# A change to a kernel

A Trainium2 kernel in raw Bass. Each change is traced through the code before it is run; then its result is given, and at the end why.

## The inputs

From the reference program:

~~~python
D_MODEL = 2048
BATCH = 1
SEQ = 256
DEPTH = 1
DEC_BATCH = 1
DEC_SEQ = 64
PAST_LEN = 128
CHUNK = 64
WINDOW = 128
WIN_CHUNKS = WINDOW // CHUNK
HEAD_DIM = 64
ATTN_WIDTH = D_MODEL // 2
N_Q_HEADS = ATTN_WIDTH // HEAD_DIM
N_KV_HEADS = N_Q_HEADS // 4
GQA_GROUP = N_Q_HEADS // N_KV_HEADS
KV_WIDTH = N_KV_HEADS * HEAD_DIM
POOL_WINDOWS = (2, 4, 8, 16)
N_POOL_GROUPS = len(POOL_WINDOWS)
POOL_WIDTH = D_MODEL - ATTN_WIDTH
POOL_GROUP_WIDTH = POOL_WIDTH // N_POOL_GROUPS
POOL_HIST = max(POOL_WINDOWS) - 1
D_FF = 4 * D_MODEL
PLE_DIM = 256
IN_WIDTH = ATTN_WIDTH + 2 * KV_WIDTH + POOL_WIDTH + 2 * D_MODEL
NORM_EPS = 1e-6
MASK_VALUE = -1e30
kernel_name = "chunk_causal_swa_sink_pool_hybrid_step"
_drawn_inputs = setup_inputs
def setup_inputs(seed: int = 0) -> dict:
    key = jax.random.key(seed)
    ks = jax.random.split(key, 24)
    nrm = lambda k, shape, s=1.0: (jax.random.normal(k, shape, jnp.float32) * s)
    gain = lambda k, shape: 1.0 + 0.1 * jax.random.normal(k, shape, jnp.float32)
    return {
        'x_prompt': nrm(ks[0], (BATCH, SEQ, D_MODEL)),
        'x_sample': nrm(ks[1], (DEC_BATCH, DEC_SEQ, D_MODEL)),
        'cache_k': nrm(ks[2], (DEPTH, DEC_BATCH, WINDOW, N_KV_HEADS, HEAD_DIM)),
        'cache_v': nrm(ks[3], (DEPTH, DEC_BATCH, WINDOW, N_KV_HEADS, HEAD_DIM)),
        'state_pool': nrm(ks[4], (DEPTH, DEC_BATCH, POOL_HIST, POOL_WIDTH)),
        'p_prompt': nrm(ks[5], (DEPTH, BATCH, SEQ, PLE_DIM)),
        'p_sample': nrm(ks[6], (DEPTH, DEC_BATCH, DEC_SEQ, PLE_DIM)),
        'g_mix': gain(ks[7], (DEPTH, D_MODEL)),
        'w_in': nrm(ks[8], (DEPTH, D_MODEL, IN_WIDTH), D_MODEL ** -0.5),
        'attn_sinks': nrm(ks[9], (DEPTH, N_Q_HEADS), 0.5),
        'w_branch_a': nrm(ks[10], (DEPTH, ATTN_WIDTH, D_MODEL), ATTN_WIDTH ** -0.5),
        'pool_group_w': nrm(ks[11], (DEPTH, N_POOL_GROUPS, POOL_GROUP_WIDTH, POOL_GROUP_WIDTH), POOL_GROUP_WIDTH ** -0.5),
        'pool_scale': gain(ks[12], (DEPTH, POOL_WIDTH)),
        'w_branch_b': nrm(ks[13], (DEPTH, POOL_WIDTH, D_MODEL), POOL_WIDTH ** -0.5),
        'w_out': nrm(ks[14], (DEPTH, D_MODEL, D_MODEL), D_MODEL ** -0.5),
        'g_mlp': gain(ks[15], (DEPTH, D_MODEL)),
        'w_up': nrm(ks[16], (DEPTH, D_MODEL, D_FF), D_MODEL ** -0.5),
        'w_down': nrm(ks[17], (DEPTH, D_FF, D_MODEL), D_FF ** -0.5),
        'g_ple': gain(ks[18], (DEPTH, D_MODEL)),
        'w_ple_gate': nrm(ks[19], (DEPTH, D_MODEL, D_MODEL), D_MODEL ** -0.5),
        'w_ple_proj': nrm(ks[20], (DEPTH, PLE_DIM, D_MODEL), PLE_DIM ** -0.5),
        'g_ple_post': gain(ks[21], (DEPTH, D_MODEL)),
        'g_final': gain(ks[22], (D_MODEL,)),
    }
def setup_inputs(seed=0):
    import zlib
    import numpy as np
    out = dict(_drawn_inputs(seed))
    spreads = {}
    factors = {'attn_sinks': 8.0, 'g_ple': 4.642}
    for name, (base, spread) in spreads.items():
        noise = np.random.default_rng([zlib.crc32(name.encode()), seed]).standard_normal(out[name].shape)
        drawn = base * np.exp(spread * noise) if base else spread * noise
        out[name] = __import__('jax').numpy.asarray(drawn.astype(out[name].dtype))
    for name, factor in factors.items():
        out[name] = (out[name] * factor).astype(out[name].dtype)
    return out
~~~

## The kernel

This version passes the check below. Parts that the changes do not touch are left out, as marked.

~~~python
from contextlib import ExitStack, contextmanager
import concourse.bass as bass
from concourse import mybir
ALU = mybir.AluOpType
ACT = mybir.ActivationFunctionType
AX = mybir.AxisListType
F32 = mybir.dt.float32
F32R = mybir.dt.float32r
P = 128
D = 2048
SEQ, DEC = 256, 64
T = DEC + SEQ
CHUNK = 64
HD = 64
NH, NKV = 16, 4
FF = 4 * D
PLE = 256
POOL_W = (16, 8, 4, 2)
HIST = max(POOL_W) - 1
EPS = 1e-6
MASK = -1e30
KD = D // P
KA = KD // 2
KP = PLE // P
NPAIR = NKV * HD // P
QPP = KA // NPAIR
FB = 4
KF = FF // P // FB
TILES = 16
UNIT = TILES * P
HALF = UNIT // 2
RAW = 4
SPLIT = 4
BANKS = 4
AHEAD = 2
SPLIT_AFTER = (6, 12)
U_KV = 0
U_Q = U_KV + 2 * NPAIR
U_U = U_Q + KA
U_POOL = U_U + KA
U_MIX = U_POOL + 1
MIX = 6
U_OUT = U_MIX + KA * MIX
U_P0 = U_OUT + KD
U_MLP = U_P0 + 1
U_P1 = U_MLP + (FB - 1) * 2 * KF
U_LAST = U_P1 + 1
U_GATE = U_LAST + 2 * KF
UNITS = U_GATE + KD
C_U = U_U
C_POOL = U_POOL
C_MIX = C_POOL + KA
C_OUT = C_MIX + KA * 8
C_P0 = C_OUT + KD
C_MLP = C_P0 + KD // 2
C_P1 = C_MLP + (FB - 1) * 2 * KF
C_LAST = C_P1 + KD // 2
C_GATE = C_LAST + 2 * KF
assert RAW == 4 and not any(c % BANKS for c in (C_U, C_POOL, C_MIX, C_OUT, C_P0, C_MLP, C_P1, C_LAST, C_GATE))
KX = 3 * CHUNK + SEQ
NB = T // CHUNK
KEYS = 2 * CHUNK
def window(b):
    return 0 if b == 0 else CHUNK * (b + 1)
PL = 2 * HIST + T
PL_S, PL_P = HIST, 2 * HIST + DEC
GROUPS = [(b, p) for p in range(NPAIR) for b in range(NB)]
NG = len(GROUPS)
STEPS = NG + 3
U_STEP = U_Q + QPP
assert U_STEP + STEPS - 1 == U_POOL
DOUBLINGS = [POOL_W[c * P * len(POOL_W) // (KA * P)].bit_length() - 1 for c in range(KA)]
DOUBLED = [sum(DOUBLINGS[:c + 1]) for c in range(KA)]
@contextmanager
def fours(eng, first, end):
    with eng.Fori(0, (end - first) // 4, 1) as k:
        yield k * 4 + first
LAST_BLOCKS = (0, P, T - P)
LAST_NEW = (0, P, 2 * P)
NL = len(LAST_BLOCKS)
Y_PARTS = ((0, 1), (1, 3), (3, 6), (6, 11), (11, KD))
BUSY = (4 * P, 4 * P, 4 * P, 2 * P, 2 * P, 2 * P, T // 2, T // 2, T, T, T, T)
def small_ready(eng, used, full, u, n, o):
    if o % 4 == 3:
        eng.wait_ge(used, 2 * u + o // 4 + 1)
    else:
        eng.wait_ge(full, 6 * n + 3 * (o // 4) + o % 4 + 1)
def encoder_step(nc, x, cache_k, cache_v, hist, p_in, weights, gains, post_scale, sinks, alibi,
                 inv_count, ident_in, y, kv_prompt, kv_sample, pool_out):
    ctx = ExitStack()
    with ctx:
        def sb(name, cols, dt=F32, on=ctx):
            return on.enter_context(nc.sbuf_tensor(name, [P, cols], dt))
        def psum(name):
            return ctx.enter_context(nc.psum_tensor(name, [P, 512], F32))
        def sem(name):
            return ctx.enter_context(nc.semaphore(name))
        raw = sb("raw", RAW * UNIT)
        w_hi = sb("w_hi", SPLIT * HALF, F32R)
        w_lo = sb("w_lo", SPLIT * HALF, F32R)
        xa_hi, xa_lo = sb("xa_hi", KD * T, F32R), sb("xa_lo", KD * T, F32R)
        h = sb("h", KD * T)
        kx = h[:, KA * T:KA * T + NPAIR * KX]
        vx = h[:, KA * T + NPAIR * KX:KA * T + 2 * NPAIR * KX]
        with ExitStack() as early:
            d_hi, d_lo = sb("d_hi", KA * T, F32R, early), sb("d_lo", KA * T, F32R, early)
            vt = sb("vt", NB * NPAIR * P, F32, early)
            bias = sb("bias", KA * KEYS, F32, early)
            prob = sb("prob", 3 * QPP * KEYS, F32, early)
            prob_t = sb("prob_t", 2 * QPP * P, F32, early)
            odd_sum = prob_t[:, 0:T]
            mx, neg, rs, es, rec = (sb(n, NG * QPP, F32, early) for n in ("mx", "neg", "rs", "es", "rec"))
        xb_hi, xb_lo = sb("xb_hi", KD * T, F32R), sb("xb_lo", KD * T, F32R)
        with ExitStack() as early:
            a_hi, a_lo = sb("a_hi", KA * T, F32R, early), sb("a_lo", KA * T, F32R, early)
            with ExitStack() as earlier:
                q = sb("q", KA * T, F32, earlier)
# ... lines 118 to 134 left out
        tv = sb("tv", 2 * T)
        sq = sb("sq", 2 * T)
        sumsq, esum = sb("sumsq", T), sb("esum", T)
        r = sb("r", T)
        ones, ident = sb("ones", P), sb("ident", P)
        g_all = sb("g_all", 5 * KD)
        G_MIX, G_MLP, G_PLE, G_POST, G_FIN = range(5)
        pscale = sb("pscale", KA)
        sink, sink_in = sb("sink", KA), sb("sink_in", 2 * KA)
        def gain(g, c):
            return g_all[:, bass.ds(g * KD + c, 1)]
        def tt(c):
            return bass.ds(c * T, T)
        def duo(t, parity):
            return t[:, parity * T:(parity + 1) * T]
        def x_square(c):
            return duo(tv if c & 2 else sq, c % 2)
        acc = [psum(f"acc{i}") for i in range(BANKS)]
        sm_ps = ctx.enter_context(nc.psum_tensor("sm_ps", [P, 2 * 512], F32))
        s_ps, m_ps = sm_ps[:, 0:512], sm_ps[:, 512:1024]
        scores = (s_ps, m_ps)
        t_ps, o_ps = psum("t_ps"), psum("o_ps")
        sums = (m_ps, s_ps)
        raw_in = [sem(f"raw_in{i}") for i in range(RAW)]
        hi_done = sem("hi_done")
        lo_done = sem("lo_done")
        used = sem("used")
        full = sem("full")
        taken = sem("taken")
        first_in = [sem(f"first_in{u}") for u in range(AHEAD)]
        x_in = [sem(f"x_in{i}") for i in range(4)]
        gains_in, const_in = sem("gains_in"), sem("const_in")
        kv_cache = sem("kv_cache")
        h_in = sem("h_in")
        p_loaded = sem("p_loaded")
        out_small = sem("out_small")
        y_out = sem("y_out")
        fill = sem("fill")
        xh, xl = sem("xh"), sem("xl")
        xs = sem("xs")
        xadd, xodd = sem("xadd"), sem("xodd")
        n_mm = sem("n_mm")
        n_var = sem("n_var")
        n_first = sem("n_first")
        n_std = sem("n_std")
        n_r = sem("n_r")
        v_tr, v_copy = sem("v_tr"), sem("v_copy")
        sink_done = sem("sink_done")
        line_a = sem("line_a")
        line_s = sem("line_s")
        dbl = sem("dbl")
        p_d = sem("p_d")
        ph, pl = sem("ph"), sem("pl")
        bh = sem("bh")
        at_qk = sem("at_qk")
        at_s = sem("at_s")
        at_c = sem("at_c")
# ... lines 192 to 195 left out
        at_t, at_tc = sem("at_t"), sem("at_tc")
        at_o = sem("at_o")
        at_h, at_l = sem("at_h"), sem("at_l")
        ms = sem("ms")
        mv = sem("mv")
# ... lines 201 to 212 left out
        CONSTS = 16 * (8 + 4 * NPAIR)
        block = ctx.enter_context(nc.Block())
        @block.sync
        def _(sp):
            def load(u, slot):
                nc.sync.dma_start(raw[:, slot * UNIT:(slot + 1) * UNIT],
                                  weights[bass.ds(u * P, P), :]).then_inc(raw_in[slot], 16)
            def load_half(u, half, done):
                cols = half * HALF
                nc.sync.dma_start(raw[:, u * UNIT + cols:u * UNIT + cols + HALF],
                                  weights[u * P:(u + 1) * P, cols:cols + HALF]).then_inc(done, 16)
            def load_x(i):
                part = slice(i * 4 * T, (i + 1) * 4 * T)
                nc.sync.dma_start(h[:, part], x[:, part]).then_inc(x_in[i], 16)
# ... lines 227 to 236 left out
            for dst, src in ((pscale, post_scale), (icnt, inv_count), (ident, ident_in), (hst, hist)):
                nc.sync.dma_start(dst[:, :], src).then_inc(const_in, 16)
            load(3, 3)
            for n in range(4 * NPAIR):
# ... lines 241 to 248 left out
            for n in range(4):
                side, odd = divmod(n, 2)
                to, of = (slice(h * CHUNK, (h + 1) * CHUNK) for h in (odd, side))
                nc.sync.dma_start(sink_in[to, side * KA:(side + 1) * KA], sinks[of, :]).then_inc(const_in, 16)
            with fours(sp, RAW, UNITS - UNITS % RAW) as u:
                for s in range(RAW):
# ... lines 255 to 277 left out
            def probabilities(g):
                pool.wait_ge(at_r, g + 1)
                pg = prob[:, (g % 3) * QPP * KEYS:(g % 3 + 1) * QPP * KEYS].rearrange("p (c k) -> p c k", c=QPP)
                of = rec[:, g * QPP:(g + 1) * QPP].unsqueeze(2).broadcast_to([P, QPP, KEYS])
                nc.gpsimd.tensor_tensor(pg, pg, of, ALU.mult).then_inc(at_p, 1)
# ... lines 283 to 313 left out
        def _(pe):
            def unit(u, parity, chunk, bank, depth, x_hi, x_lo, moving=None, ready=None, inner=False):
                for t in range(TILES):
                    o, k = divmod(t, depth)
                    half = t // 8
                    if t % 8 == 0:
                        pe.wait_ge(lo_done, 2 * u + (half + 1))
                    if k == 0 and not (isinstance(chunk, int) and chunk + o < BANKS):
                        pe.wait_ge(taken, chunk + (o - BANKS + 1))
                    if ready:
                        ready(o, k)
                    at = (2 * parity + half) * HALF + (t % 8) * P
                    out = acc[(bank + o) % BANKS][:, 0:T]
                    m = moving(o, k) if moving else k
                    nc.tensor.matmul(out, w_hi[:, at:at + P], x_hi[:, m * T:(m + 1) * T], start=k == 0, stop=False)
                    nc.tensor.matmul(out, w_hi[:, at:at + P], x_lo[:, m * T:(m + 1) * T], start=False, stop=False)
                    mm = nc.tensor.matmul(out, w_lo[:, at:at + P], x_hi[:, m * T:(m + 1) * T],
                                          start=False, stop=k == depth - 1)
                    if t % 8 == 7:
                        mm.then_inc(used, 1)
                    elif inner and k == depth - 1:
                        mm.then_inc(full, 1)
            def partition_sum(n, *sources):
                if n >= 2:
                    pe.wait_ge(n_var, n - 1)
                for i, src in enumerate(sources):
                    mm = nc.tensor.matmul(sums[n % 2][:, 0:T], ones[:, :], src,
                                          start=i == 0, stop=i == len(sources) - 1)
                mm.then_inc(n_mm, 1)
            def step(i):
                if 0 <= i - 2 < NG:
                    g = i - 2
                    pe.wait_ge(at_p, g + 1)
                    if g:
                        pe.wait_ge(at_tc, g)
                    for c in range(QPP):
                        at = ((g % 3) * QPP + c) * KEYS
                        mm = nc.tensor.transpose(t_ps[:, c * P:(c + 1) * P], prob[:, at:at + KEYS], ident[:, :])
                    mm.then_inc(at_t, 1)
                if i < NG:
                    b, p = GROUPS[i]
                    if i:
                        pe.wait_ge(at_s, i)
                    else:
                        pe.wait_ge(v_copy, 3)
                    if b == 0:
                        pe.wait_ge(taken, U_Q + (p + 1) * QPP)
                    kc = p * KX + window(b)
                    for c in range(QPP // 2):
                        qc = ((p * QPP // 2 + c) * NB + b) * P
                        for side in range(2):
                            rows = slice(side * HD, (side + 1) * HD)
                            mm = nc.tensor.matmul(scores[side][:, c * KEYS:(c + 1) * KEYS], q[rows, qc:qc + P],
                                                  kx[rows, kc:kc + KEYS], start=True, stop=True)
                    mm.then_inc(at_qk, 1)
                if 0 <= i - 3 < NG:
                    g = i - 3
                    b, p = GROUPS[g]
                    pe.wait_ge(at_tc, g + 1)
                    if g:
                        pe.wait_ge(at_l, g)
                    src = prob_t[:, (g % 2) * QPP * P:(g % 2 + 1) * QPP * P].rearrange(
                        "k (s c t) -> k s c t", s=2, c=QPP)
                    for side in range(2):
                        at = (b * NPAIR + p) * P + side * HD
                        out = o_ps[side * HD:(side + 1) * HD, 0:QPP * CHUNK].rearrange("d (c t) -> d c t", c=QPP)
                        mm = nc.tensor.matmul(out, vt[:, at:at + HD], src[:, side, :, :], start=True, stop=True)
                    mm.then_inc(at_o, 1)
            for u in range(U_KV, U_STEP):
                unit(u, u % 2, u, u % BANKS, KD, xa_hi, xa_lo,
                     ready=(lambda o, k: pe.wait_ge(xl, k + 1)) if u == 0 else None)
                if u == 2:
                    pe.wait_ge(xadd, KD // 2)
                    pe.wait_ge(xodd, KD // 2 + 1)
                    partition_sum(0, sumsq[:, :], odd_sum)
            pe.wait_ge(taken, U_Q)
            pe.wait_ge(kv_cache, 32)
            pe.wait_ge(const_in, CONSTS)
            for n in range(NB * NPAIR):
                b, p = divmod(n, NPAIR)
                at = p * KX + window(b)
                mm = nc.tensor.transpose((s_ps, t_ps, o_ps)[n // 4][:, (n % 4) * P:(n % 4 + 1) * P],
                                         vx[:, at:at + KEYS], ident[:, :])
                if n % 4 == 3 or n == NB * NPAIR - 1:
                    mm.then_inc(v_tr, 1)
            for u in range(U_STEP, U_POOL):
                unit(u, u % 2, u, u % BANKS, KD, xa_hi, xa_lo)
                step(u - U_STEP)
            unit(U_POOL, U_POOL % 2, C_POOL, 0, 2, d_hi, d_lo, moving=lambda o, k: o // 2 * 2 + k,
                 ready=lambda o, k: pe.wait_ge(pl, o // 2 * 2 + k + 1), inner=True)
            step(STEPS - 1)
            with pe.Fori(0, KA // 2, 1) as j:
                for g in range(2):
                    u, c, par = j * (2 * MIX) + (U_MIX + g * MIX), j * 16 + (C_MIX + g * 8), U_MIX + g * MIX
                    for s in range(4):
                        unit(u + s, (par + s) % 2, c + s, s, KD, xa_hi, xa_lo)
                    pe.wait_ge(at_l, NG)
                    unit(u + 4, (par + 4) % 2, c + 4, 0, KA, a_hi, a_lo)
                    unit(u + 5, (par + 5) % 2, c + 6, 2, KA, b_hi, b_lo)
            with fours(pe, U_OUT, U_P0) as u:
# ... lines 414 to 416 left out
            def embed(u, chunk):
                unit(u, u % 2, chunk, 0, KP, p_hi, p_lo, moving=lambda o, k: k,
                     ready=lambda o, k: pe.wait_ge(el, k + 1), inner=True)
            embed(U_P0, C_P0)
            pe.wait_ge(fa, 2 + KD)
            partition_sum(1, sumsq[:, :])
            def up_down(u0, c0, n, at, between=None):
                with fours(pe, 0, KF) as i:
                    for s in range(4):
                        unit(i + u0 + s, (at + s) % 2, i + c0 + s, s, KD, xa_hi, xa_lo,
                             ready=(lambda o, k: pe.wait_ge(fl, k + 1)) if s == 0 else None)
                if between:
                    between()
                with fours(pe, 0, KF) as i:
                    for s in range(4):
                        unit(i + u0 + (KF + s), (at + s) % 2, i + c0 + (KF + s), s, KF, xb_hi, xb_lo,
                             ready=(lambda o, k: pe.wait_ge(ul, n + (2 + k + 1))) if s == 0 else None)
# ... lines 434 to 436 left out
            def embedding_sum():
                pe.wait_ge(e_add, KD)
                partition_sum(2, esum[:, :])
            up_down(U_LAST, C_LAST, (FB - 1) * KF, U_LAST, embedding_sum)
            def gate(u, s, ready=None):
                unit(u + s, (U_GATE + s) % 2, u + (s + C_GATE - U_GATE), s, KD, xa_hi, xa_lo, ready=ready)
            for s in range(4):
                gate(U_GATE, s, (lambda o, k: pe.wait_ge(fl, KD + k + 1)) if s == 0 else None)
                if s == 0:
                    pe.wait_ge(fa, 2 + 2 * KD)
                    partition_sum(3, sumsq[:, :])
            with fours(pe, U_GATE + 4, UNITS) as u:
                for s in range(4):
                    gate(u, s)
            pe.wait_ge(fa, 2 + 3 * KD - 1)
            for i, at in enumerate(LAST_BLOCKS):
                mm = nc.tensor.matmul(m_ps[:, i:i + 1], sumsq[:, at:at + P], ones[:, 0:1], start=True, stop=True)
            mm.then_inc(n_mm, 1)
            for i, cols in enumerate(BUSY):
                nc.tensor.matmul((o_ps, s_ps)[i % 2][:, 0:cols], w_hi[:, 0:P], xa_hi[:, 0:cols], start=True, stop=True)
            pe.wait_ge(fs, 3 * KD)
            for i, at in enumerate(LAST_BLOCKS):
                last = (KD - 1) % 2 * T + at
                mm = nc.tensor.matmul(t_ps[:, i:i + 1], sq[:, last:last + P], ones[:, 0:1], start=True, stop=True)
            mm.then_inc(n_mm, 1)
            pe.wait_ge(n_r, 4 * 5)
            for i, at in enumerate(LAST_BLOCKS):
                new = LAST_NEW[i]
                mm = nc.tensor.matmul(s_ps[:, new:at + P], last_r[:, i:i + 1].broadcast_to([P, P]),
                                      ident[:, new - at:P], start=True, stop=True)
            mm.then_inc(spread, 1)
        @block.scalar
        def _(act):
            def split(u, at, halves=range(2)):
                slot = at % RAW
                for half in halves:
                    in_halves = isinstance(u, int) and u < AHEAD
                    if in_halves and half == 0:
                        act.wait_ge(first_in[u], 16)
                    elif half == 0 or in_halves:
                        act.wait_ge(raw_in[slot], rounds(u, at))
                    if not (isinstance(u, int) and u < AHEAD):
                        act.wait_ge(used, 2 * u + (half - SPLIT + 1))
                    dst = (2 * (at % 2) + half) * HALF
                    src = slot * UNIT + half * HALF
                    nc.scalar.activation(w_hi[:, dst:dst + HALF], raw[:, src:src + HALF],
                                         ACT.Copy).then_inc(hi_done, 1)
            def rounds(u, at):
                return 4 * u + (16 - 4 * (at % RAW))
            def ahead(u, at, halves=range(2)):
                split(u + AHEAD, at + AHEAD, halves)
            def root(n, var, out, cols=T):
                act.wait_ge(n_var, n + 1)
                nc.scalar.activation(out[:, 0:cols], var[:, 0:cols], ACT.Sqrt).then_inc(n_std, 1)
            act.wait_ge(hc, 2)
            nc.scalar.activation(sg[:, 0:1], ones[:, 0:1], ACT.Sqrt)
            split(0, 0, [0])
            act.wait_ge(gains_in, 16)
            for c in range(KD):
                if c % 4 == 0:
                    act.wait_ge(x_in[c // 4], 16)
                nc.scalar.activation(xa_hi[:, tt(c)], h[:, tt(c)], ACT.Copy, scale=gain(G_MIX, c)).then_inc(xh, 1)
                if c == 7:
                    split(0, 0, [1])
# ... lines 501 to 509 left out
            for line, cache in ((kx, cache_k), (vx, cache_v)):
                nc.scalar.dma_start(line.rearrange("p (n k) -> p n k", n=NPAIR)[:, :, 0:CHUNK],
                                    cache.rearrange("(n p) k -> p n k", p=P)).then_inc(kv_cache, 16)
            root(0, sumsq, r)
            for u in range(2, U_STEP):
                ahead(u, u)
            act.wait_ge(taken, U_Q)
            act.wait_ge(kv_cache, 32)
            for n, line in enumerate((kx, vx)):
                lv = line.rearrange("p (n k) -> p n k", n=NPAIR)
                for dst, cols in ((kv_sample, lv[:, :, 0:KEYS]), (kv_prompt, lv[:, :, KX - KEYS:KX])):
                    nc.scalar.dma_start(dst[n].rearrange("(n p) k -> p n k", p=P), cols).then_inc(out_small, 16)
            for n, bank in enumerate((s_ps, t_ps, o_ps)):
                act.wait_ge(v_tr, n + 1)
                m = min(4, NB * NPAIR - 4 * n) * P
                nc.scalar.activation(vt[:, 4 * n * P:4 * n * P + m], bank[:, 0:m], ACT.Copy).then_inc(v_copy, 1)
            def step(i):
                if 0 <= i - 2 < NG:
                    g = i - 2
                    act.wait_ge(at_t, g + 1)
                    if g >= 2:
                        act.wait_ge(at_o, g - 1)
                    nc.scalar.activation(prob_t[:, (g % 2) * QPP * P:(g % 2 + 1) * QPP * P], t_ps[:, :],
                                         ACT.Copy).then_inc(at_tc, 1)
                if i < NG:
                    act.wait_ge(at_m, i + 1)
                    for c in range(QPP):
                        at = ((i % 3) * QPP + c) * KEYS
                        n = i * QPP + c
                        nc.scalar.activation(prob[:, at:at + KEYS], prob[:, at:at + KEYS], ACT.Exp,
                                             bias=neg[:, n:n + 1], accum_out=rs[:, n:n + 1])
                    mine = slice(i * QPP, (i + 1) * QPP)
                    nc.scalar.activation(es[:, mine], es[:, mine], ACT.Exp).then_inc(at_e, 1)
                if 0 <= i - 3 < NG:
                    g = i - 3
                    b, p = GROUPS[g]
                    act.wait_ge(at_o, g + 1)
                    dst = a_hi[:, :].rearrange("p (c t) -> p c t", c=KA)[:, p * QPP:(p + 1) * QPP,
                                                                         b * CHUNK:(b + 1) * CHUNK]
                    nc.scalar.activation(dst, o_ps[:, 0:QPP * CHUNK].rearrange("p (c t) -> p c t", c=QPP),
                                         ACT.Copy).then_inc(at_h, 1)
            def pool_high(c):
                act.wait_ge(p_d, 2 * c + 2)
                nc.scalar.activation(d_hi[:, tt(c)], duo(tv, c % 2), ACT.Copy).then_inc(ph, 1)
            for u in range(U_STEP, U_U):
                ahead(u, u)
                step(u - U_STEP)
            act.wait_ge(const_in, CONSTS)
            for u in range(U_U, U_POOL):
                c = u - U_U
                line = pline[:, (c % 2) * PL:(c % 2 + 1) * PL]
                if c >= 2:
                    act.wait_ge(p_d, 2 * (c - 1))
                nc.scalar.activation(line[:, 0:HIST], hst[:, c * HIST:(c + 1) * HIST], ACT.Copy).then_inc(line_a, 1)
                ahead(u, u)
                act.wait_ge(taken, C_U + c + 1)
                for m, at in enumerate((PL_S + DEC - HIST, PL - HIST)):
                    ins = nc.scalar.activation(tail[:, (2 * c + m) * HIST:(2 * c + m + 1) * HIST],
                                               line[:, at:at + HIST], ACT.Copy)
                ins.then_inc(line_s, 1)
                if c:
# ... lines 571 to 573 left out
            for c in range(KA):
# ... lines 575 to 578 left out
                small_ready(act, used, full, U_POOL, 0, c)
                nc.scalar.activation(b_hi[:, tt(c)], acc[c % BANKS][:, 0:T], ACT.Copy,
                                     scale=pscale[:, c:c + 1]).then_inc(bh, 1)
            act.wait_ge(line_s, KA)
            nc.scalar.dma_start(pool_out, tail[:, :]).then_inc(out_small, 16)
            ahead(U_POOL, U_POOL)
            step(STEPS - 1)
            act.wait_ge(at_qk, NG)
            act.wait_ge(out_small, 16 * 5)
            nc.scalar.dma_start(h[:, :], x).then_inc(h_in, 16)
# ... lines 589 to 600 left out
            def finish(n, c, g, high, parity):
                square(n, parity)
                nc.scalar.activation(high[:, tt(c)], duo(tv, parity), ACT.Copy, scale=gain(g, c)).then_inc(fh, 1)
                nc.scalar.activation(h[:, tt(c)], duo(tv, parity), ACT.Copy).then_inc(hc, 1)
            def square(n, parity):
                act.wait_ge(fa, n + 1)
                nc.scalar.activation(duo(sq, parity), duo(tv, parity), ACT.Square).then_inc(fs, 1)
            def out_chunks(first, end):
                with fours(act, first, end) as i:
                    for s in range(4):
                        ahead(i + (U_OUT + s), U_OUT + s)
                        act.wait_ge(taken, i + (C_OUT + s + 1))
                        finish(i + s, i + s, G_MLP, xa_hi, s % 2)
            out_chunks(0, KD - 4)
            act.wait_ge(p_loaded, 16)
            for k in range(KP):
                nc.scalar.activation(p_hi[:, tt(k)], p_raw[:, tt(k)], ACT.Copy).then_inc(eh, 1)
            out_chunks(KD - 4, KD)
            ahead(U_P0, U_P0)
            root(1, sumsq, r)
            def up(u0, c0, n, at):
                with fours(act, 0, KF) as i:
                    for s in range(4):
                        ahead(i + u0 + s, at + s)
                        act.wait_ge(taken, i + c0 + (s + 1))
                        act.wait_ge(ul, i + n + (s + 1))
                        nc.scalar.activation(duo(sq, s % 2), duo(tv, s % 2), ACT.Square)
                        nc.scalar.activation(xb_hi[:, bass.ds((i + s) * T, T)], duo(tv, s % 2),
                                             ACT.Square).then_inc(uh, 1)
# ... lines 630 to 637 left out
            def last_down(first, end):
                with fours(act, first, end) as i:
                    for s in range(4):
                        ahead(i + (U_LAST + KF + s), U_LAST + KF + s)
                        act.wait_ge(taken, i + (C_LAST + KF + s + 1))
                        finish(i + (KD + s), i + s, G_PLE, xa_hi, s % 2)
# ... lines 644 to 648 left out
            def gate(n, parity):
                act.wait_ge(taken, n + (C_GATE + 1))
                nc.scalar.activation(duo(tv, parity), duo(tv, parity), ACT.Sigmoid).then_inc(gs, 1)
                if isinstance(n, int) and n == KD - 1:
                    nc.scalar.activation(sg[:, 0:1], ones[:, 0:1], ACT.Sqrt)
                act.wait_ge(gv, 3 * n + 3)
                if not (isinstance(n, int) and n == KD - 1):
                    square(n + 2 * KD, parity)
                nc.scalar.activation(h[:, tt(n)], duo(tv, parity), ACT.Copy, scale=gain(G_FIN, n)).then_inc(hc, 1)
            for c in range(4):
                if c:
# ... lines 660 to 670 left out
            for i, (a, z) in enumerate(Y_PARTS):
                act.wait_ge(yv, i + 1)
                nc.scalar.dma_start(y[:, a * T:z * T], h[:, a * T:z * T]).then_inc(y_out, 16)
            act.wait_ge(y_out, 16 * len(Y_PARTS))
        @block.vector
        def _(dve):
            def split(u, at, halves=range(2)):
                for half in halves:
                    dve.wait_ge(hi_done, 2 * u + (half + 1))
                    dst = (2 * (at % 2) + half) * HALF
                    src = (at % RAW) * UNIT + half * HALF
                    nc.vector.tensor_tensor(w_lo[:, dst:dst + HALF], raw[:, src:src + HALF],
                                            w_hi[:, dst:dst + HALF], ALU.subtract).then_inc(lo_done, 1)
            def ahead(u, at, halves=range(2)):
                split(u + AHEAD, at + AHEAD, halves)
            def factor(n, var, out, cols=T):
                inverse_root(n, var, out, cols)
                newton(n, var, out, cols)
            def inverse_root(n, var, out, cols=T):
                dve.wait_ge(n_mm, n + 1)
                mean = nc.vector.tensor_scalar(var[:, 0:cols], sums[n % 2][:, 0:cols], 1.0 / D, EPS, ALU.mult, ALU.add)
                if n == 4:
                    mean.then_inc(n_first, 1)
                    dve.wait_ge(n_first, 1)
                    dve.wait_ge(n_mm, n + 2)
                    mean = nc.vector.scalar_tensor_tensor(out=var[:, 0:cols], in0=t_ps[:, 0:cols], scalar=1.0 / D,
                                                          in1=var[:, 0:cols], op0=ALU.mult, op1=ALU.add)
                mean.then_inc(n_var, 1)
                dve.wait_ge(n_std, n + 1)
                nc.vector.reciprocal(out[:, 0:cols], out[:, 0:cols]).then_inc(n_r, 1)
            def newton(n, var, out, cols=T):
                v, f = var[:, 0:cols], out[:, 0:cols]
                dve.wait_ge(n_r, 4 * n + 1)
                nc.vector.tensor_tensor(v, v, f, ALU.mult).then_inc(n_r, 1)
                dve.wait_ge(n_r, 4 * n + 2)
                nc.vector.scalar_tensor_tensor(out=v, in0=v, scalar=-0.5, in1=f,
                                               op0=ALU.mult, op1=ALU.mult).then_inc(n_r, 1)
                dve.wait_ge(n_r, 4 * n + 3)
                nc.vector.scalar_tensor_tensor(out=f, in0=v, scalar=1.5, in1=f,
                                               op0=ALU.add, op1=ALU.mult).then_inc(n_r, 1)
                dve.wait_ge(n_r, 4 * n + 4)
            def clear_sum(n):
                nc.vector.memset(sumsq[:, :], 0.0).then_inc(zero, 1)
                dve.wait_ge(zero, n + 1)
            nc.vector.memset(ones[:, :], 1.0).then_inc(hc, 2)
            dve.wait_ge(hc, 2)
            nc.vector.memset(sumsq[:, :], 0.0).then_inc(fill, 1)
            nc.vector.memset(esum[:, :], 0.0).then_inc(ml, 2)
            dve.wait_ge(ml, 2)
            nc.vector.memset(pline[:, PL_P - HIST:PL_P], 0.0).then_inc(fa, 2)
            nc.vector.memset(pline[:, PL + PL_P - HIST:PL + PL_P], 0.0).then_inc(ul, 2)
            dve.wait_ge(fill, 1)
            dve.wait_ge(fa, 2)
            dve.wait_ge(ul, 2)
            split(0, 0, [0])
            for c in range(KD):
                dve.wait_ge(xh, c + 1)
                nc.vector.scalar_tensor_tensor(out=xa_lo[:, tt(c)], in0=h[:, tt(c)], scalar=gain(G_MIX, c),
                                               in1=xa_hi[:, tt(c)], op0=ALU.mult, op1=ALU.subtract).then_inc(xl, 1)
                if c == 7:
                    split(0, 0, [1])
# ... lines 732 to 739 left out
            for line in (kx, vx):
                nc.vector.memset(line.rearrange("p (n k) -> p n k", n=NPAIR)[:, :, 2 * CHUNK:3 * CHUNK], 0.0)
            inverse_root(0, sumsq, r)
            ahead(2, 2, [0])
            newton(0, sumsq, r)
            for n, line in enumerate((kx, vx)):
                for p in range(NPAIR):
                    u = n * NPAIR + p
                    dve.wait_ge(used, 2 * u + 2)
                    at = p * KX
                    nc.vector.tensor_tensor(line[:, at + CHUNK:at + 2 * CHUNK], acc[u][:, 0:DEC], r[:, 0:DEC], ALU.mult)
                    nc.vector.tensor_tensor(line[:, at + 3 * CHUNK:at + KX], acc[u][:, DEC:T], r[:, DEC:T],
                                            ALU.mult).then_inc(taken, 1)
                    if u == 0:
# ... lines 754 to 757 left out
            def queries(u):
                dve.wait_ge(used, 2 * u + 2)
                two, odd = divmod(u - U_Q, 2)
                nc.vector.tensor_tensor(
                    q[:, two * 2 * T:(two + 1) * 2 * T].rearrange("p (b o t) -> p b o t", b=NB, o=2)[:, :, odd, :],
                    acc[u % BANKS][:, 0:T].rearrange("p (b t) -> p b t", b=NB),
                    r[:, :].rearrange("p (b t) -> p b t", b=NB), ALU.mult).then_inc(taken, 1)
                ahead(u, u)
            for u in range(U_Q, U_STEP):
                queries(u)
            small = [0]
            def link(ins):
                small[0] += 1
                ins.then_inc(at_c, 1)
                dve.wait_ge(at_c, small[0])
            def step(i):
                if 0 <= i - 1 < NG:
                    g = i - 1
                    mine = slice(g * QPP, (g + 1) * QPP)
                    dve.wait_ge(at_e, g + 1)
                    link(nc.vector.tensor_tensor(rs[:, mine], rs[:, mine], es[:, mine], ALU.add))
                    nc.vector.reciprocal(rec[:, mine], rs[:, mine]).then_inc(at_r, 1)
                if i < NG:
                    b, p = GROUPS[i]
                    mine = slice(i * QPP, (i + 1) * QPP)
                    pg = prob[:, (i % 3) * QPP * KEYS:(i % 3 + 1) * QPP * KEYS]
                    pg3 = pg.rearrange("p (c k) -> p c k", c=QPP)
                    dve.wait_ge(at_qk, i + 1)
                    if i >= 3:
                        dve.wait_ge(at_t, i - 2)
                    nc.vector.scalar_tensor_tensor(
                        out=pg.rearrange("p (s k) -> p s k", s=2),
                        in0=sm_ps[:, :].rearrange("p (s k) -> p s k", s=2)[:, :, 0:QPP // 2 * KEYS],
                        scalar=HD ** -0.5,
                        in1=bias[:, p * QPP * KEYS:(p + 1) * QPP * KEYS].rearrange("p (s k) -> p s k", s=2),
                        op0=ALU.mult, op1=ALU.add).then_inc(at_s, 1)
                    dve.wait_ge(at_s, i + 1)
                    if b == 1:
                        link(nc.vector.memset(pg3[:, :, 0:CHUNK], MASK))
                    link(nc.vector.tensor_reduce(mx[:, mine], pg3, AX.X, ALU.max))
                    link(nc.vector.tensor_tensor(mx[:, mine], mx[:, mine], sink[:, p * QPP:(p + 1) * QPP], ALU.max))
                    link(nc.vector.tensor_scalar(neg[:, mine], mx[:, mine], -1.0, None, ALU.mult))
                    nc.vector.tensor_tensor(es[:, mine], sink[:, p * QPP:(p + 1) * QPP], neg[:, mine],
                                            ALU.add).then_inc(at_m, 1)
                if 0 <= i - 3 < NG:
                    g = i - 3
                    b, p = GROUPS[g]
                    dve.wait_ge(at_h, g + 1)
                    rows, cols = slice(p * QPP, (p + 1) * QPP), slice(b * CHUNK, (b + 1) * CHUNK)
                    nc.vector.tensor_tensor(a_lo[:, :].rearrange("p (c t) -> p c t", c=KA)[:, rows, cols],
                                            o_ps[:, 0:QPP * CHUNK].rearrange("p (c t) -> p c t", c=QPP),
                                            a_hi[:, :].rearrange("p (c t) -> p c t", c=KA)[:, rows, cols],
                                            ALU.subtract).then_inc(at_l, 1)
            def pool_mean(c):
                w = POOL_W[c // 2]
                line = pline[:, (c % 2) * PL:(c % 2 + 1) * PL]
                k = (DOUBLED[c] - 1) % 2
                sums = pacc[:, k * PL:(k + 1) * PL]
                out = duo(tv, c % 2)
                dve.wait_ge(dbl, DOUBLED[c])
                for a, z in ((PL_S, PL_S + DEC), (PL_P + HIST, PL)):
                    nc.vector.scalar_tensor_tensor(
                        out=out[:, a - HIST:z - HIST] if a == PL_S else out[:, DEC + HIST:T], in0=sums[:, a:z],
                        scalar=1.0 / w, in1=line[:, a:z], op0=ALU.mult, op1=ALU.subtract)
                g = c // 2
                nc.vector.tensor_tensor(pfix[:, :], sums[:, PL_P:PL_P + HIST], icnt[:, g * HIST:(g + 1) * HIST],
                                        ALU.mult).then_inc(p_d, 1)
                dve.wait_ge(p_d, 2 * c + 1)
                nc.vector.tensor_tensor(out[:, DEC:DEC + HIST], pfix[:, :], line[:, PL_P:PL_P + HIST],
                                        ALU.subtract).then_inc(p_d, 1)
            def pool_low(c):
                dve.wait_ge(ph, c + 1)
                nc.vector.tensor_tensor(d_lo[:, tt(c)], duo(tv, c % 2), d_hi[:, tt(c)], ALU.subtract).then_inc(pl, 1)
            dve.wait_ge(const_in, CONSTS)
            dve.wait_ge(sink_done, 4)
# ... lines 833 to 851 left out
            for c in range(KA):
# ... lines 853 to 860 left out
                nc.vector.scalar_tensor_tensor(out=b_lo[:, tt(c)], in0=acc[c % BANKS][:, 0:T],
                                               scalar=pscale[:, c:c + 1], in1=b_hi[:, tt(c)], op0=ALU.mult, op1=ALU.subtract).then_inc(taken, 1)
            ahead(U_POOL, U_POOL)
            step(STEPS - 1)
            with dve.Fori(0, KA // 2, 1) as jj:
                for g in range(2):
# ... lines 867 to 879 left out
                    for s in range(2):
# ... lines 881 to 888 left out
                        dve.wait_ge(mv, j * 2 + (s + 1))
                        nc.vector.tensor_tensor(xb_lo[:, m], sg[:, tt(s)], xb_hi[:, m], ALU.subtract).then_inc(ml, 1)
                    ahead(u + 5, at + 5)
            def residual(c, bank, out):
                nc.vector.tensor_tensor(out, h[:, tt(c)], acc[bank][:, 0:T], ALU.add).then_inc(taken, 1)
            def finish(n, c, g, high, low, parity):
                dve.wait_ge(fh, n + 1)
                nc.vector.scalar_tensor_tensor(out=low[:, tt(c)], in0=duo(tv, parity), scalar=gain(g, c),
                                               in1=high[:, tt(c)], op0=ALU.mult, op1=ALU.subtract).then_inc(fl, 1)
                add_square(n, parity)
            def add_square(n, parity):
                dve.wait_ge(fs, n + 1)
                dve.wait_ge(fa, n + 2)
                nc.vector.tensor_tensor(sumsq[:, :], sumsq[:, :], duo(sq, parity), ALU.add).then_inc(fa, 1)
            dve.wait_ge(h_in, 16)
            def out_chunks(first, end):
                with fours(dve, first, end) as i:
                    for s in range(4):
                        c = i + s
                        dve.wait_ge(used, 2 * i + (2 * (U_OUT + s) + 2))
                        dve.wait_ge(hc, c + 1)
                        residual(c, s, duo(tv, s % 2))
                        ahead(i + (U_OUT + s), U_OUT + s)
                        finish(c, c, G_MLP, xa_hi, xa_lo, s % 2)
            out_chunks(0, KD - 4)
            for k in range(KP):
                dve.wait_ge(eh, k + 1)
                nc.vector.tensor_tensor(p_lo[:, tt(k)], p_raw[:, tt(k)], p_hi[:, tt(k)], ALU.subtract).then_inc(el, 1)
            out_chunks(KD - 4, KD)
            def embed(u, n):
                for o in range(KD // 2):
                    small_ready(dve, used, full, u, 1 + n, o)
                    nc.vector.tensor_copy(e[:, tt(n * (KD // 2) + o)], acc[o % BANKS][:, 0:T]).then_inc(taken, 1)
                    if o % 4 == 3:
                        ahead(u, u, [o // 4])
# ... lines 924 to 926 left out
            def up(u0, c0, n, at):
                with fours(dve, 0, KF) as i:
                    for s in range(4):
                        dve.wait_ge(used, 2 * i + 2 * u0 + (2 * s + 2))
                        nc.vector.scalar_tensor_tensor(out=duo(tv, s % 2), in0=acc[s][:, 0:T], scalar=0.0,
                                                       in1=r[:, :], op0=ALU.max, op1=ALU.mult).then_inc(taken, 1)
                        ahead(i + u0 + s, at + s)
                        dve.wait_ge(uh, i + n + (s + 1))
                        m = bass.ds((i + s) * T, T)
                        nc.vector.tensor_tensor(xb_lo[:, m], duo(sq, s % 2), xb_hi[:, m], ALU.subtract).then_inc(ul, 1)
            with dve.Fori(0, FB - 1, 1) as b:
                up(b * (2 * KF) + U_MLP, b * (2 * KF) + C_MLP, b * KF, U_MLP)
# ... lines 939 to 946 left out
            def last_down(first, end):
                with fours(dve, first, end) as i:
                    for s in range(4):
                        dve.wait_ge(used, 2 * i + (2 * (U_LAST + KF + s) + 2))
                        dve.wait_ge(hc, i + (KD + s + 1))
                        residual(i + s, s, duo(tv, s % 2))
                        ahead(i + (U_LAST + KF + s), U_LAST + KF + s)
                        finish(i + (KD + s), i + s, G_PLE, xa_hi, xa_lo, s % 2)
# ... lines 955 to 996 left out
def _tiles(w, np):
    i, o = w.shape
    return w.reshape(i // P, P, o // P, P).transpose(2, 1, 0, 3)
def _units(w, np):
    t = _tiles(w, np)
    per = TILES // t.shape[2]
    n = t.shape[0] // per
    return t.reshape(n, per, P, t.shape[2], P).transpose(0, 2, 1, 3, 4).reshape(n, P, UNIT)
def kernel(**inputs):
# ... lines 1006 to 1034 left out
    def feature_major(s, p):
        t = np.concatenate([s, p]).T
        return np.ascontiguousarray(t.reshape(-1, P, T).transpose(1, 0, 2)).reshape(P, -1)
    def cols(v):
        return v.reshape(-1, P).T
    slope = np.power(np.float32(2.0), np.float32(-8.0) * np.arange(1, NH + 1, dtype=np.float32) / NH)
# ... lines 1041 to 1047 left out
    def cached(c):
        return c[0, 0].reshape(KEYS, NKV * HD)[CHUNK:].T
# ... lines 1050 to 1064 left out
    for name, v in arrays.items():
        v = np.ascontiguousarray(v)
        sent[f"in_{name}"] = v
        args[name] = nc.dram_tensor(f"in_{name}", v.shape, mybir.dt.from_np(v.dtype), kind="ExternalInput").ap()
    for name, shape in outs.items():
        args[name] = nc.dram_tensor(f"out_{name}", shape, F32, kind="ExternalOutput").ap()
    encoder_step(nc, **args)
    got = run_bass_kernel_spmd(nc, [sent], core_ids=[0]).results[0]
    yt = got["out_y"].reshape(P, KD, T).transpose(2, 1, 0).reshape(T, D)
    def rows(v):
        return v.T.reshape(1, 1, KEYS, NKV, HD)
    pool = got["out_pool_out"].reshape(P, KA, 2, HIST).transpose(2, 3, 1, 0).reshape(2, 1, 1, HIST, KA * P)
# ... lines 1077 to 1082 left out
~~~

## The check

Each version is built for the chip and then run in the instruction-level simulator with its race detector on. The run must end, and the outputs must be finite and agree with the reference within bounds. A version can fail by a data race, a semaphore race, a deadlock, NaN or inf, wrong values, a read of memory that it has not written, or a refusal by the build. The simulator fills memory that was never written with NaN and refuses most reads of bytes that still belong to an earlier tile.

## Change 1, to the kernel above

~~~diff
--- before.py
+++ after.py
@@ -78,8 +78,8 @@
 LAST_BLOCKS = (0, P, T - P)
 LAST_NEW = (0, P, 2 * P)
 NL = len(LAST_BLOCKS)
-Y_PARTS = ((0, 1), (1, 3), (3, 6), (6, 11), (11, KD))
-BUSY = (4 * P, 4 * P, 4 * P, 2 * P, 2 * P, 2 * P, T // 2, T // 2, T, T, T, T)
+Y_PARTS = ((0, 1), (1, 2), *((c, c + 2) for c in range(2, KD, 2)))
+WARM = 14
 def small_ready(eng, used, full, u, n, o):
     if o % 4 == 3:
         eng.wait_ge(used, 2 * u + o // 4 + 1)
@@ -147,6 +147,8 @@
             return bass.ds(c * T, T)
         def duo(t, parity):
             return t[:, parity * T:(parity + 1) * T]
+        def value(g):
+            return slice(g % 2 * QPP * CHUNK, (g % 2 + 1) * QPP * CHUNK)
         def x_square(c):
             return duo(tv if c & 2 else sq, c % 2)
         acc = [psum(f"acc{i}") for i in range(BANKS)]
@@ -173,6 +175,7 @@
         xh, xl = sem("xh"), sem("xl")
         xs = sem("xs")
         xadd, xodd = sem("xadd"), sem("xodd")
+        cleared = sem("cleared")
         n_mm = sem("n_mm")
         n_var = sem("n_var")
         n_first = sem("n_first")
@@ -370,15 +373,19 @@
                     g = i - 3
                     b, p = GROUPS[g]
                     pe.wait_ge(at_tc, g + 1)
-                    if g:
-                        pe.wait_ge(at_l, g)
+                    if g >= 2:
+                        pe.wait_ge(at_l, g - 1)
                     src = prob_t[:, (g % 2) * QPP * P:(g % 2 + 1) * QPP * P].rearrange(
                         "k (s c t) -> k s c t", s=2, c=QPP)
                     for side in range(2):
                         at = (b * NPAIR + p) * P + side * HD
-                        out = o_ps[side * HD:(side + 1) * HD, 0:QPP * CHUNK].rearrange("d (c t) -> d c t", c=QPP)
+                        out = o_ps[side * HD:(side + 1) * HD, value(g)].rearrange("d (c t) -> d c t", c=QPP)
                         mm = nc.tensor.matmul(out, vt[:, at:at + HD], src[:, side, :, :], start=True, stop=True)
                     mm.then_inc(at_o, 1)
+            pe.wait_ge(cleared, 1)
+            for i in range(WARM):
+                nc.tensor.matmul((t_ps, o_ps)[i % 2][:, :], d_lo[:, 0:P], d_lo[:, 0:4 * P],
+                                 start=True, stop=True)
             for u in range(U_KV, U_STEP):
                 unit(u, u % 2, u, u % BANKS, KD, xa_hi, xa_lo,
                      ready=(lambda o, k: pe.wait_ge(xl, k + 1)) if u == 0 else None)
@@ -452,13 +459,21 @@
             for i, at in enumerate(LAST_BLOCKS):
                 mm = nc.tensor.matmul(m_ps[:, i:i + 1], sumsq[:, at:at + P], ones[:, 0:1], start=True, stop=True)
             mm.then_inc(n_mm, 1)
-            for i, cols in enumerate(BUSY):
-                nc.tensor.matmul((o_ps, s_ps)[i % 2][:, 0:cols], w_hi[:, 0:P], xa_hi[:, 0:cols], start=True, stop=True)
+            for m in (P - 1, P // 2):
+                for i in range(3):
+                    nc.tensor.matmul((o_ps, t_ps)[i % 2][0:m, 0:T], w_hi[:, 0:m], xa_hi[:, 0:T], start=True, stop=True)
+            for i in range(3):
+                nc.tensor.matmul((o_ps, t_ps)[i % 2][:, 0:T], w_hi[:, 0:2 * P:2], xa_hi[:, 0:T], start=True, stop=True)
+            for i in range(4):
+                rows = slice(i % 2 * HD, (i % 2 + 1) * HD)
+                nc.tensor.matmul((o_ps, t_ps)[i % 2][:, 0:T], w_hi[rows, 0:P], xa_hi[rows, 0:T], start=True, stop=True)
             pe.wait_ge(fs, 3 * KD)
             for i, at in enumerate(LAST_BLOCKS):
                 last = (KD - 1) % 2 * T + at
                 mm = nc.tensor.matmul(t_ps[:, i:i + 1], sq[:, last:last + P], ones[:, 0:1], start=True, stop=True)
             mm.then_inc(n_mm, 1)
+            for i in range(5):
+                nc.tensor.matmul(o_ps[:, :], w_hi[:, 0:P], xa_hi[:, 0:4 * P], start=True, stop=True)
             pe.wait_ge(n_r, 4 * 5)
             for i, at in enumerate(LAST_BLOCKS):
                 new = LAST_NEW[i]
@@ -546,7 +561,7 @@
                     act.wait_ge(at_o, g + 1)
                     dst = a_hi[:, :].rearrange("p (c t) -> p c t", c=KA)[:, p * QPP:(p + 1) * QPP,
                                                                          b * CHUNK:(b + 1) * CHUNK]
-                    nc.scalar.activation(dst, o_ps[:, 0:QPP * CHUNK].rearrange("p (c t) -> p c t", c=QPP),
+                    nc.scalar.activation(dst, o_ps[:, value(g)].rearrange("p (c t) -> p c t", c=QPP),
                                          ACT.Copy).then_inc(at_h, 1)
             def pool_high(c):
                 act.wait_ge(p_d, 2 * c + 2)
@@ -712,6 +727,7 @@
             def clear_sum(n):
                 nc.vector.memset(sumsq[:, :], 0.0).then_inc(zero, 1)
                 dve.wait_ge(zero, n + 1)
+            nc.vector.memset(d_lo[:, 0:4 * P].bitcast(F32), 0.0).then_inc(cleared, 1)
             nc.vector.memset(ones[:, :], 1.0).then_inc(hc, 2)
             dve.wait_ge(hc, 2)
             nc.vector.memset(sumsq[:, :], 0.0).then_inc(fill, 1)
@@ -805,7 +821,7 @@
                     dve.wait_ge(at_h, g + 1)
                     rows, cols = slice(p * QPP, (p + 1) * QPP), slice(b * CHUNK, (b + 1) * CHUNK)
                     nc.vector.tensor_tensor(a_lo[:, :].rearrange("p (c t) -> p c t", c=KA)[:, rows, cols],
-                                            o_ps[:, 0:QPP * CHUNK].rearrange("p (c t) -> p c t", c=QPP),
+                                            o_ps[:, value(g)].rearrange("p (c t) -> p c t", c=QPP),
                                             a_hi[:, :].rearrange("p (c t) -> p c t", c=KA)[:, rows, cols],
                                             ALU.subtract).then_inc(at_l, 1)
             def pool_mean(c):
~~~

### Trace

1. Hunks in order.
 - `Y_PARTS` goes from 5 parts to 9. `BUSY` goes and `WARM = 14` comes.
 - New `value(g)` picks columns 0:256 or 256:512, since QPP * CHUNK = 4 * 64.
 - New semaphore `cleared`.
 - PE value matmuls: `at_l` wait relaxed, output at `o_ps[..., value(g)]`.
 - 14 warm matmuls on `d_lo` into `t_ps`/`o_ps`.
 - Tail filler matmuls: new shapes, banks `o_ps`/`t_ps`, and five more into `o_ps`.
 - ACT and DVE reads of `o_ps` take `value(g)`.
 - DVE memset of `d_lo[:, 0:512]` as F32, incrementing `cleared`.

2. `Y_PARTS`: (0,1), (1,2), then (2,4) up to (14,16). The parts are contiguous and cover 16 chunks. ACT issues nine DMAs, each after `yv >= i + 1`, and waits for `16 * len(Y_PARTS)` = 144, which nine DMAs supply. The DVE lines that raise `yv` are left out, so their use of the tuple cannot be read. No printed line contradicts the new tuple.

3. `value(g)`: for even g columns 0:256, for odd g 256:512. `o_ps` has 512 fp32 columns, exactly one 2 KiB bank. The PE write, the ACT read and the DVE read all use g = i - 3, so the halves match. In-bounds and right in value.

4. Is each half protected against its own reuse? For g = 2 PE waits `at_l >= 1`, i.e. DVE has read g = 0. For g = 9 it waits `at_l >= 8`, so g = 7 is read. NG = 10. The byte ranges are safe: DVE waits `at_h` first, so ACT has read as well.

5. Is the bank protected? Both halves are one bank and every value write covers partitions 0-127 through its two sides. The Trainium skill, "PSUM — Partial Sum Buffer", states that a TensorE write and a ScalarE or VectorE read of one bank and quadrant at once collide, disjoint columns included. So the write of g must be ordered with the reads of g - 1. Previously `pe.wait_ge(at_l, g)` did it. For g = 1 there is now no `at_l` wait at all.

6. Search for another path, at PE `step(4)`, value matmul g = 1.
 - Its wait is `at_tc >= 2`. ACT gives the second `at_tc` at the beginning of ACT `step(3)` (g = 1 there). The ACT read of `o_ps` for g = 0 is at the end of that same `step(3)`, after the `at_m >= 4` wait and the Exp instructions. The wait therefore says nothing of it.
 - The transpose in PE `step(4)` waits `at_p >= 3`. That comes from the pool engine after `at_r >= 3`, given at the beginning of DVE `step(3)`, which needed `at_e >= 3` from ACT `step(2)`. None of these waits for the g = 0 read.
 - The scores wait `at_s >= 4`, given in DVE `step(3)`. The DVE read of `o_ps` for g = 0 is at the end of that step, after `at_s`, the reduction and `at_m`.

7. Could the projection unit before the step order it? `unit(U_STEP + 4)` needs `lo_done` for its own weights, split by `ahead` at U_STEP + 2. On ACT that precedes `step(2)`. Its `taken` wait reaches chunk + o - 3, i.e. `taken >= U_STEP + 1`, which is the drain of unit U_STEP. Neither proves the end of ACT or DVE `step(3)`. Part of the DVE loop is left out, but these semaphore values are old ones and cannot rest on the g = 0 read.

8. A middle trip, i = 8, g = 5. PE waits `at_tc >= 6`, `at_l >= 4` (g = 3 read), `at_p >= 7`, `at_s >= 8`. The ACT and DVE reads for g = 4 are at the end of their `step(7)`; `at_l >= 5` is not asked. Last trip, i = 12, g = 9: `at_l >= 8`, while g = 8 is read in ACT and DVE `step(11)`. There PE `step(12)` does no transpose or scores, leaving only `at_tc >= 10`, given early in ACT `step(11)`. The preceding `U_POOL` unit waits `taken` for bank reuse and `pl` values, whose DVE producers are partly left out; this could order the last trip, but not the earlier ones. So nothing printed orders the write of one half with reads of the other half for g = 1 onward.

9. Warm matmuls. `d_lo` is written in columns 0:512 by the memset, and PE waits `cleared >= 1`. That is DVE's first instruction and waits for nothing, so no hang. `d_lo` has KA * T = 2560 columns; stationary 128 and moving 512 are within limits. Output is a full bank of `t_ps` or `o_ps`. The later V transposes on PE overwrite, in program order, the columns that ACT copies to `vt`, and ACT reads only after `v_tr`. DVE overwrites `d_lo` in `pool_low` only after `used` counts from units behind the warm matmuls; MATMULs complete in order. Whether the builder accepts an F32 memset as producer for an F32R operand, the Trainium skill does not say; zero has the same bits either way.

10. Tail fillers. m = 127 and m = 64 read `w_hi[:, 0:m]` and write `[0:m, 0:320]`, at partition 0. The step-2 slice gives 128 columns inside 2048 per tensor half-pair. The 64-row matmuls start at partitions 0 and 64, a legal row tile, and the two row tiles write different banks, `o_ps` and `t_ps`, so the row-tile warning is met. `t_ps` is next written by PE with `start=True` in columns 0:3 and signalled by `n_mm`. The five late fillers write only `o_ps`, so they do not touch the `t_ps` that DVE then reads, nor `m_ps`. No reader of `o_ps` remains there. They add no wait, and ACT writes no more `w_hi` after the last unit.

11. Weighing. The fillers and warm matmuls close, and the values would be right. What remains is the relaxed wait: PE may write one half of the `o_ps` bank while ACT or DVE reads the other, with no semaphore chain between them. Bytes are disjoint, so only a check at bank level or an actual overlap in time shows it; a long projection unit between steps makes real overlap less frequent. The forecast is a PSUM bank conflict in the attention steps, first possible at g = 1, with a pass as the alternative.

Verdict before the run: it fails with a data race (chance of passing: 42 in 100).

### Result

The version failed with a data race.

~~~text
PsumBankConflict: PSUM bank conflict (core 0): PE WRITE(o_ps) and the earlier Activation READ(o_ps) both use PSUM bank 7, partitions 0-31, and nothing orders them: the earlier instruction is Activation instruction #94 and engine PE is only synchronized with Activation instructions through #88.
Prior Instruction I-4619 : ACT Activation wait:S[at_o]>=1 out=[dt.float32r@a_hi_set:[[2560, 128], [320, 4], [1, 64]]] in=[dt.float32@o_ps_set:[[512, 128], [1, 256]], 0, 1, 0] func=ActivationFunctionType.Copy  update:S[at_h]++1
Current Instruction I-1100 :  PE Matmult wait:S[at_tc]>=2 out=[dt.float32@o_ps_set+256:[[512, 64], [1, 256]]] in=[dt.float32@prob_t_set+512:[[1024, 128], [1, 256]], dt.float32@vt_set+256:[[1280, 128], [1, 64]]] start_tensor_calc=True stop_tensor_calc=True tile_size=(128, 64) tile_position=(0, 0) 
~~~

## Trying a fix

Steps 5 and 6 found it: PE's g = 1 value matmul, at `o_ps` column 256, waits `at_tc>=2`, while ACT's `at_o>=1` read uses columns 0:256 of the same bank. All eight banks are allocated, so PE must wait `at_l >= g` for every g from 1.

~~~diff
--- before.py
+++ after.py
@@ -374,6 +374,6 @@
                     b, p = GROUPS[g]
                     pe.wait_ge(at_tc, g + 1)
-                    if g >= 2:
-                        pe.wait_ge(at_l, g - 1)
+                    if g:
+                        pe.wait_ge(at_l, g)
                     src = prob_t[:, (g % 2) * QPP * P:(g % 2 + 1) * QPP * P].rearrange(
                         "k (s c t) -> k s c t", s=2, c=QPP)
~~~

DVE raises `at_l` to g only after its read of group g - 1, which itself follows ACT's read through `at_h`, so both reads precede the next write of the bank. The wait is the one the passing kernel had, so no cycle of waits is new. The column halves, warm matmuls and tail fillers stay. What remains is a fault hidden behind the first: the left-out `yv` increments, or the new tail shapes. Chance of passing: 88 in 100.

The patched version passed the check.

The run confirms that the restored wait cures the fault; the patched version was not run on a chip. It gives up the overlap of one group's write with the reads before it; `value(g)` stays without that gain. The cause's "must wait `at_l >= g` for every g" is too strong: another order would serve, and step 8 leaves open whether g = 9 has one. The `yv` remark concerned left-out lines.

## Why change 1 failed

The Trainium skill's "PSUM — Partial Sum Buffer" gives the deciding rule: a TensorE write and a ScalarE or VectorE read of one bank and quadrant collide even at disjoint columns. Before the change `pe.wait_ge(at_l, g)` kept them apart; without it VectorE's read is exposed too, because it comes after ScalarE's read through `at_h`. A chip is exposed as well: the page reports an error and wrong read data when such accesses overlap; not run.

The trace in hindsight. Steps 5 and 6 decided it and hold: they name the bank rule and the unordered pair. The failing result settles step 11's doubt whether the conflict would be reported although the columns are disjoint. The F32 memset of `d_lo`, left open in step 9, got past the build, and the patched version passed with it, with the nine output parts of step 2 and with the tail fillers of step 10. Steps 2, 7 and 8 rested partly on left-out lines: those that raise `yv`, part of the VectorE loop, and the producers before the last trip.

To carry over. When a PSUM buffer is split into two halves so that a wait can be relaxed by one group, check whether both halves share a bank and a quadrant. If they do, TensorE's write of one half and the other engines' reads of the other half still need an order between them, whichever comes first.
